# A change to a kernel

A Trainium2 kernel in raw Bass. Each change is traced through the code before it is run; then its result is given, and at the end why.

## The inputs

From the reference program:

~~~python
D_MODEL = 1024
BATCH = 1
SEQ = 256
DEPTH = 4
CTX_LEN = 256
GRID_W = 64
N_MIXERS = 3
WIDTH = D_MODEL
POOL_WINDOWS = (2, 4, 8, 16)
N_POOL_GROUPS = 4
POOL_GROUP = WIDTH // N_POOL_GROUPS
HEAD_DIM = 64
N_HEADS = WIDTH // HEAD_DIM
WIN_ROWS_MAX = 8
WIN_COLS = 16
CONV_WIDTH = 3
EPS = 1e-6
N_POOL_LAYERS = (DEPTH + 2) // 3
N_NA_LAYERS = (DEPTH + 1) // 3
N_CONV_LAYERS = DEPTH // 3
DEPTH_2 = 2
CHUNK = 64
D_HEAD = 64
QBLOCK = 128
ROPE_THETA = 10000.0
A_HEADS = 4
A_DV = 2 * D_HEAD
B_HEADS = 8
B_LOOKBACK = 8
B_BAND = (B_LOOKBACK + 1) * CHUNK
B_MAX_REL = 256
B_REL_SIZE = CHUNK + B_MAX_REL
C_HEADS = 4
C_DV = 2 * D_HEAD
N_BRANCH = 3
D_FF = 2816
A_QK = A_HEADS * 2 * D_HEAD
A_V = A_HEADS * A_DV
B_QKV = B_HEADS * D_HEAD
C_QK = C_HEADS * D_HEAD
C_V = C_HEADS * C_DV
SPLITS = (A_QK, A_QK, A_V, B_QKV, B_QKV, B_QKV, C_QK, C_QK, C_V, C_V, N_BRANCH * D_MODEL)
IN_COLS = sum(SPLITS)
_drawn_inputs = setup_inputs
def setup_inputs(seed=0):
    out = dict(first_inputs(seed))
    for name, value in second_inputs(seed + 1).items():
        if name != "x":
            out[name + "_2"] = value
    return out
def setup_inputs(seed=0):
    import zlib
    import numpy as np
    out = dict(_drawn_inputs(seed))
    spreads = {}
    factors = {'norm_g': 2.746,
     'na_rpb': 8.0,
     'conv_db': 8.0,
     'ffn1_norm_2': 3.905,
     'a_q_norm_2': 7.157,
     'a_k_norm_2': 6.998,
     'a_lambda_k1_2': 3.426,
     'a_subln_2': 13.165,
     'b_q_norm_2': 8.0,
     'b_k_norm_2': 8.0,
     'c_out_norm_2': 6.845,
     'ffn2_norm_2': 3.981,
     'b_rel_bias_2': 3.465}
    for name, (base, spread) in spreads.items():
        noise = np.random.default_rng([zlib.crc32(name.encode()), seed]).standard_normal(out[name].shape)
        drawn = base * np.exp(spread * noise) if base else spread * noise
        out[name] = __import__('jax').numpy.asarray(drawn.astype(out[name].dtype))
    for name, factor in factors.items():
        out[name] = (out[name] * factor).astype(out[name].dtype)
    return out
~~~

## The kernel

This version passes the check below. Parts that the changes do not touch are left out, as marked.

~~~python
from contextlib import ExitStack
import concourse.bass as bass
from concourse import mybir
F32 = mybir.dt.float32
F32R = mybir.dt.float32r
ALU = mybir.AluOpType
ACT = mybir.ActivationFunctionType
AX = mybir.AxisListType
P = 128
D = 1024
SEQ = 256
NT = SEQ // P
KC = D // P
EPS = 1e-6
DEPTH = 4
HD = 64
GRID_W = 64
NA_HEADS = 16
RPB_C = 31
RPB_HEAD = 15 * RPB_C
LAYERS = 2
FF = 2816
FF_PAIRS, FF_REST = 5, 256
# ... lines 24 to 30 left out
ADA_COLS = 6
ADA_FIRST = 4
ADA_PAIRED = 10
ADA_ORDER = (0, 2, 1, 3) + tuple(range(4, DEPTH * ADA_COLS))
ADA_AT = {"p0_in": {5: 4, 7: 5, 9: 6, 11: 7, 13: 8, 15: 9},
          "na_in": {5: 10, 7: 11, 9: 12, 11: 13, 13: 14, 15: 15, 17: 16, 19: 17},
          "cv_in": {5: 18, 9: 19, 13: 20, 26: 21}, "p3_in": {5: 22, 11: 23}}
ADA_SUMMED = (5, 7, 9) + tuple(range(10, DEPTH * ADA_COLS))
# ... lines 39 to 42 left out
C_COND, C_FFN1, C_MIX, C_FFN2, C_PSCALE, C_DW, C_DB, C_ADAB, C_NORMG = 0, 16, 32, 48, 64, 80, 104, 112, 208
NCOL = 240
AQ, AK, AV, BQ, BK, BV, CQ, CK, CV, CG, GATES = 0, 512, 1024, 1536, 2048, 2560, 3072, 3328, 3584, 4096, 4608
NA_COLS, NA_CTX, CTX_RES = 4096, 8192, 12288
POOL_COLS = 2048
# ... lines 48 to 50 left out
NA_ROW = 7680
# ... lines 52 to 64 left out
MIX_TURNS = ((AK, 4), (AK + 256, 6), (AQ, 0), (AQ + 256, 2), (BK, 12), (BK + 256, 14), (BQ, 8), (BQ + 256, 10), (CK, 18), (CQ, 16))
MIX_TURN_AT = {11: (0, 1), 13: (2, 3), 17: (4, 5), 19: (6, 7), 31: (8, 9)}
MIX_UNITS, MIX_SOFT, MIX_FIRST = 10, 8, 16
MIX_Y = {1: (41, 4, 8, 12), 0: (45, 6, 0, 4), 2: (49, 4, 16, 20)}
MERGED_BANK = (0, 1, 4, 5)
# ... lines 70 to 77 stand in the diff
G0, B0, GN = {}, {}, {}
_g = _b = 0
for _name, _ng, _nb in PLAN:
    G0[_name], B0[_name], GN[_name] = _g, _b, _ng
# ... lines 82 to 85 left out
def ada_of(stage, n):
    return {g - 4 * n: a for g, a in ADA_AT.get(stage, {}).items() if g // 4 == n}
# ... lines 88 to 90 left out
    def one(self, what):
        self.n += 1
        self.marks[self.name, what] = self.n
        return 1
    def count(self, what):
        return self.marks.get((self.name, what), 1)
def on(base, step, i):
    return base if i is None else i * step + base
def free(ap, dims, at=0):
    return bass.AP(ap.tensor, ap.offset + at, [list(ap.ap[0])] + [list(d) for d in dims])
def program(nc, I, out, marks):
    na_rows = nc.dram_tensor("na_rows", (GRID_W, NA_ROW), F32, kind="Internal").ap()
    rel_rows = nc.dram_tensor("rel_rows", (LAYERS, P, REL_PITCH), F32, kind="Internal").ap()
    with ExitStack() as ctx:
        def sb(name, shape, dt=F32):
            return ctx.enter_context(nc.sbuf_tensor(name, shape, dt))
        def sem(name):
            return ctx.enter_context(nc.semaphore(name))
        raw = sb("raw", [P, SLOTS, SLOT])
        w_hi = sb("w_hi", [P, SLOTS, SLOT], F32R)
# ... lines 111 to 121 stand in the diff
        na_mask = sb("na_mask", [P, SEQ])
        cols = sb("cols", [P, NCOL])
        mods = sb("mods", [P, DEPTH * 24, 2])
        gains = sb("gains", [P, DEPTH, 2, KC])
# ... lines 126 to 129 left out
        mix_cols = sb("mix_cols", [P, 8])
        lam = sb("lam", [P, 8])
        stat = sb("stat", [P, 64])
        rstat = sb("rstat", [P, 64])
        eps = sb("eps", [P, 1])
        warm = sb("warm", [P, 16])
# ... lines 136 to 141 stand in the diff
        raw_in = [sem(f"raw_in{s}") for s in range(SLOTS)]
        ada_in = [[sem(f"ada_in{u}{k}") for k in range(4)] for u in range(2)]
        ada_used, ada_turned, ada_read = sem("ada_used"), sem("ada_turned"), sem("ada_read")
# ... lines 145 to 147 left out
        group_used = sem("group_used")
        acc_free = [sem("acc_free0"), sem("acc_free1")]
        param_in, x_in, ctx_in, const_in = sem("param_in"), sem("x_in"), sem("ctx_in"), sem("const_in")
        bias_in = [sem("bias_in0"), sem("bias_in1")]
        scratch_in, rel_in = sem("scratch_in"), sem("rel_in")
        bias_masked = sem("bias_masked")
        table_in = sem("table_in")
# ... lines 155 to 157 left out
        pe_done, act_done, dve_done = sem("pe_done"), sem("act_done"), sem("dve_done")
        pe_s, act_s, dve_s, part_s = (Signal(x, n, marks) for x, n in ((pe_done, "pe"), (act_done, "act"), (dve_done, "dve"), (ada_part, "part")))
        def reads(b, i=None):
            return on(b // 2 + 2, 1, i)
# ... lines 162 to 169 left out
        def ada_sum(a, c, dims, at=0):
            return free(qt[:, 0:1, 0:1], dims, 16 * SEQ + 2 * P + (c if conditions(a) > 1 else a % 2) * 512 + at)
        def ada_bank(b, n, tiles):
            return bank_of_tile(b - 1, 3 - n if tiles > NT else 3)
        def bank_of_tile(b, t):
            return 2 * (b % 2) + t % 2 + 4 * (t // 2)
        def qk_lo_at(chunk):
            base, width = ((0, NA_COLS), (D, NA_COLS), (NA_CTX, 2048))[chunk // 8]
            return base + (chunk % 2) * width + (chunk % 8) // 2 * SEQ, width
        def qk_lo(chunk, rows, at, n):
            o, _ = qk_lo_at(chunk)
            return proj_r[rows, o + at:o + at + n]
        def qk_lo_pair(k):
            o, width = qk_lo_at(2 * k)
# ... lines 184 to 186 left out
        def na_rows_of(u, dims, at=0):
            where, o = ((full, 0), (full, 1024), (proj, CTX_RES))[u % 3]
# ... lines 189 to 202 left out
            return (1, 0, 1)[j // 4]
        def hidden_ready(engine, name, l, j):
# ... lines 205 to 211 stand in the diff
            else:
                engine.wait_ge(pe_done, pe_s.count(("sum", stage, t, nb)))
        def x_made(engine, stage, t, nb):
            if t == 1:
                engine.wait_ge(acc_free[(B0[stage] + nb) % 2], reads(B0[stage] + nb))
            else:
                engine.wait_ge(dve_done, dve_s.count(("x", stage, t, nb)))
# ... lines 219 to 226 left out
        def end_of(stage):
            return G0[stage] + GN[stage] - 1
        def pj(col, n, width, t=None, at=0, p0=0, p1=P):
            base = proj[p0:p1, 0:1]
            if t is None:
                return free(base, [[width, NT], [1, n]], at + col)
            return free(base, [[1, n]], at + t * width + col)
        block = ctx.enter_context(nc.Block())
        @block.sync
        def _(sp):
# ... lines 237 to 245 left out
            def ada_weights(a):
                v = I["ada_w"][ADA_ORDER[a] // ADA_COLS].rearrange("(c p) n -> p c n", p=P)
                for k in range(4):
                    before = a - 2 if a <= ADA_PAIRED else a - 1
# ... lines 250 to 408 left out
        def _(act):
            parts = [0]
            def split(n, i=None):
                for _ in range(n):
                    s = parts[0]
                    g = s
                    if g >= GROUPS:
                        return
                    act.wait_ge(raw_in[g % SLOTS], on(16 * (g // SLOTS + 1), 16, i))
                    act.activation(w_hi[:, g % SLOTS, :], raw[:, g % SLOTS, :],
                                   ACT.Copy).then_inc(hi_done, 1)
                    parts[0] += 1
            def load(dst, src, s):
                act.dma_start(dst, src).then_inc(s, 16)
# ... lines 423 to 442 left out
            def rms_halves(key, prev, t):
# ... lines 444 to 449 left out
                act.activation(rstat[:, t:t + 1], stat[:, 2 * t + 1:2 * t + 2], ACT.Sqrt, bias=stat[:, 8 + t:9 + t],
                               scale=1.0 / D).then_inc(act_done, act_s.one(("rms", key, t)))
# ... lines 452 to 506 left out
            def after_half(key, prev, k, gain):
# ... lines 508 to 510 left out
                rows_normed(key, 0)
                split(1)
# ... lines 513 to 525 stand in the diff
                    o = s * 1024 + nb * 512
# ... lines 527 to 533 stand in the diff
                        load(free(qt[:, 0:1, 0:1], [[1, D]]), bass.AP(I["final_g"].tensor, 0, [[0, P], [1, D]]), final_gain_in)
# ... lines 535 to 574 stand in the diff
                               ACT.Copy, scale=0.125 if k < 4 else 1.0).then_inc(act_done, act_s.one(("qk_hi", "na", k)))
            def na_z_high(k):
                act.wait_ge(dve_done, dve_s.count(("na_z", k)))
                act.wait_ge(group_used, end_of("na_in") + 1)
                act.activation(xt_hi[0][:, 2 * k:2 * k + 2, :], ps[:, NA_Z_BANK[k], :].rearrange("p (c n) -> p c n", c=2),
                               ACT.Copy).then_inc(act_done, act_s.one(("xhi", "naz", 0, k)))
            def na_gate(n):
                g = G0["na_in"] + 4 * n
                act.wait_ge(group_used, g + 4)
                act.activation(pj(3 * D + (n - 6) * 512, 512, NA_COLS), ps[:, 0:2, :], ACT.Tanh,
                               scale=0.5).then_inc(act_done, act_s.one(("na_tanh", n)))
# ... lines 586 to 708 left out
                def pair_of(n):
                    return ps[:, 2 * ((b + n) % 2):2 * ((b + n) % 2) + 2, :]
# ... lines 711 to 887 left out
        def _(pe):
            held, turned = {}, set()
            def read_out(bank):
                if bank in held:
                    reader, what = held.pop(bank)
                    pe.wait_ge(reader.sem, reader.count(what))
            def mm3(o, t, chunk, hi, lo, start, stop, s=None):
                s, at = t // 2 if s is None else s, slice((t % 2) * P, (t % 2 + 1) * P)
                h, c = xt_hi[s][:, chunk, at], xt_lo[s][:, chunk, at]
                pe.matmul(o, h, hi, start=start, stop=False)
                pe.matmul(o, h, lo, start=False, stop=False)
                return pe.matmul(o, c, hi, start=False, stop=stop)
            def bank_of(b, t):
                return 2 * (b % 2) + t % 2 + 4 * (t // 2)
            def weights(g, i=None):
                pe.wait_ge(lo_done, on(g + 1, 8, i))
                return g % SLOTS
            def ada_products(a, bank):
                for k in range(4):
                    pe.wait_ge(ada_in[ada_place(a)][k], ada_loads(a))
                    for c in range(2):
                        m = 2 * k + c
                        for j in range(4):
                            last = pe.matmul(ps[32 * j:32 * j + 32, bank, 0:P], cond[:, m, :],
                                             free(ada_slot(k, a), [[P, 4], [1, 32]], c * 512 + 32 * j), start=m == 0, stop=m == KC - 1)
                    last.then_inc(ada_used, 1)
            def ada_total(a, bank):
                n = conditions(a)
                pe.wait_ge(ada_used, 4 * a + 4)
                for j in range(4):
                    for c in range(n):
                        last = pe.matmul(ps[32 * j:32 * j + 32, bank, 0:P], pick[:, 1 - c:33 - c], ada_sum(a, c, [[P, 4], [1, 32]], 32 * j),
                                         start=c == 0, stop=c == n - 1)
                last.then_inc(ada_totalled, 1)
# ... lines 922 to 1034 left out
            def blocks(stage, n, nw, key, tiles=(0, 1)):
                g, b = G0[stage], B0[stage]
                ada = [ada_of(stage, j) for j in range(n)]
# ... lines 1038 to 1055 left out
            def last_chunks(stage, key, k0, k1, tiles, place, then, buf=None):
                g, b = G0[stage], B0[stage]
                turn_at = k0 + (1 if stage[0] in "fm" else 2)
                for t in tiles:
                    for nb in range(2):
                        for k in range(k0, k1):
# ... lines 1062 to 1066 left out
                                    x_made(pe, stage, 3, 1)
                                turn_tile(then, 0)
# ... lines 1069 to 1076 stand in the diff
                                last.then_inc(group_used, 1)
                        if t != tiles[-1] or nb == 0:
                            last.then_inc(pe_done, pe_s.one(("sum", stage, t, nb)))
            def turn(key, s, k, src, reader, first=0, bank=None):
                if bank is None:
                    bank = 4 + (k + first) % 4
                read_out(bank)
                for c in range(2):
                    for t in range(NT):
                        last = pe.transpose(ps[:, bank, c * SEQ + t * P:c * SEQ + (t + 1) * P], src(t, c), ident[:])
                last.then_inc(pe_done, pe_s.one(("tp", key, s, k)))
                held[bank] = reader
            def gates(key, l, s=0):
                for nb in range(2):
                    bank = gate_bank(key, s, nb)
                    read_out(bank)
                    for c in range(4):
                        col = mods[:, 24 * l + 16 + nb * 4 + c, s:s + 1]
                        last = pe.transpose(ps[:, bank, c * P:(c + 1) * P], free(col, [[0, P]]), ident[:])
                    last.then_inc(pe_done, pe_s.one(("gate", key, s, nb)))
# ... lines 1097 to 1115 stand in the diff
                                lo, hi = ((0, P + POOL_REACH), (P - POOL_REACH, SEQ))[t]
                                last = pe.matmul(ps[:, bank, c * SEQ + lo:c * SEQ + hi],
                                                 pj((2 * k + c) * P, P, POOL_COLS, t=t, at=s * 2 * POOL_COLS),
                                                 free(bias[:, 0:1], [[1, hi - lo]], k * 512 + t * SEQ + lo), start=t == 0, stop=t == 1,
# ... lines 1120 to 1158 stand in the diff
                                       w_lo[:, s, nb * 512:(nb + 1) * 512], k == 0, False)
                    if some[-1] == tiles[-1]:
# ... lines 1161 to 1172 stand in the diff
                    for k in range(4):
                        out_group(k, (2, 3))
                last_chunks(name + "_out", name + "z", 4, 8, (2, 3, 0, 1)[-2 * streams:], lambda k: k, "na" if streams > 1 else "f10")
# ... lines 1176 to 1396 left out
                        pe.wait_ge(reader.sem, reader.count(("qt", l, k)))
# ... lines 1398 to 1529 left out
        def _(dve):
# ... lines 1531 to 1537 left out
            dve.wait_ge(pe_done, pe_s.count("cols"))
            dve.tensor_copy(cols[:], ps[:, 4, 0:NCOL]).then_inc(dve_done, dve_s.one("cols"))
            dve.wait_ge(dve_done, dve_s.count("cols"))
            dve.wait_ge(act_done, act_s.count("cond"))
            def ada_block(a, bank):
                n, to = conditions(a), 4 * ADA_ORDER[a]
                if a in ADA_SUMMED:
                    dve.wait_ge(ada_totalled, ADA_SUMMED.index(a) + 1)
                else:
                    dve.wait_ge(ada_used, 4 * a + 4)
                if a > 1:
                    dve.wait_ge(ada_read, a - 1)
                dve.transpose(ps[:, bank, P:2 * P], ps[:, bank, 0:P]).then_inc(ada_turned, 1)
# ... lines 1551 to 1557 stand in the diff
                for c in range(n):
                    for m in range(KC):
                        k, half = m // 2, m % 2
                        w, scale = ada_slot(k, a)[:, half * 512:(half + 1) * 512], cond[:, m, c:c + 1]
                        if half == 0 and c == 0:
                            dve.wait_ge(ada_in[ada_place(a)][k], ada_loads(a))
                        if c + m:
                            before = (c, m - 1) if m else (c - 1, KC - 1)
                            if before[1] % 2 and before[0] == n - 1:
                                dve.wait_ge(ada_used, 4 * a + (before[1] + 1) // 2)
                            else:
                                dve.wait_ge(ada_part, part_s.count((a, *before)))
                        if m == 0:
                            last = dve.tensor_scalar(acc, w, scale, None, ALU.mult)
                        else:
                            to = acc if m < KC - 1 else ada_sum(a, c, [[1, 512]])
                            last = dve.scalar_tensor_tensor(out=to, in0=w, scalar=scale, in1=acc, op0=ALU.mult, op1=ALU.add)
                        if half and c == n - 1:
# ... lines 1576 to 1588 stand in the diff
            def ada_beside(stage, n, tiles):
                ada_sums(stage, n, tiles)
                ada_turns(stage, n, tiles)
# ... lines 1592 to 1596 left out
            def layer_gains(l):
                dve.wait_ge(ada_read, ADA_COLS * l + 4)
                for c in range(2 if l < 2 else 1):
                    dve.scalar_tensor_tensor(
                        out=gains[:, l, c, :], in0=mods[:, 24 * l + 8:24 * l + 16, c], scalar=1.0,
                        in1=cols[:, C_NORMG + 8 * l:C_NORMG + 8 * l + 8], op0=ALU.add, op1=ALU.mult).then_inc(dve_done, dve_s.one(("gains", l, c)))
                dve.wait_ge(dve_done, dve_s.count(("gains", l, 1 if l < 2 else 0)))
            def first_gains(half):
                dve.wait_ge(ada_read, 2 * half + 2)
# ... lines 1606 to 1625 left out
            def scaled_tile(key, t, scale, shift, half=None):
                n = KC // units_of(t)
                some = range(units_of(t)) if half is None else units_of_half(t, half)
# ... lines 1629 to 1637 left out
            def full_units(key, t, units, scale, shift):
                n = KC // units_of(t)
                for u in units:
# ... lines 1641 to 1644 left out
                    last.then_inc(dve_done, dve_s.one(("full", key, t, u)))
            def low_of_tile(key, t, u, n):
                dve.wait_ge(act_done, act_s.count(("xhi", key, t, u)))
                at = (slice(None), slice(u * n, (u + 1) * n), slice((t % 2) * P, (t % 2 + 1) * P))
                dve.tensor_tensor(xt_lo[t // 2][at], ps[:, turn_bank(key, t, u), 0:n * P].rearrange("p (c n) -> p c n", c=n),
                                  xt_hi[t // 2][at].bitcast(F32), ALU.subtract).then_inc(dve_done, dve_s.one(("xt", key, t, u)))
            def low_of_normed(key, t, gain, unit=None):
                for u in range(4) if unit is None else (unit,):
                    dve.wait_ge(act_done, act_s.count(("xhi", key, t, u)))
                    for f in (2 * u, 2 * u + 1):
                        last = dve.scalar_tensor_tensor(
                            out=xt_lo[0][:, f, t * P:(t + 1) * P], in0=ps[:, turn_bank(key, t, u), (f % 2) * P:(f % 2 + 1) * P],
                            scalar=cols[:, gain + f:gain + f + 1], in1=xt_hi[0][:, f, t * P:(t + 1) * P].bitcast(F32),
                            op0=ALU.mult, op1=ALU.subtract)
# ... lines 1659 to 1669 stand in the diff
                                         scalar=scale, in1=qk_hi[:, 2 * k:2 * k + 2, :].bitcast(F32), op0=ALU.mult,
                                         op1=ALU.subtract).then_inc(dve_done, dve_s.one(("qk_lo", key, k)))
            def pair_of(b, s=0):
                k = 4 * s + 2 * (b % 2)
                return ps[:, k:k + 2, :]
            def bank_of(b, t):
                return 2 * (b % 2) + t % 2 + 4 * (t // 2)
# ... lines 1677 to 1721 left out
            def after_half(key, prev, factor, gain):
# ... lines 1723 to 1730 left out
                x_made(dve, prev, 1, 1)
                normed(key, 1)
# ... lines 1733 to 1766 stand in the diff
                    ada_beside("na_in", n, 4)
                    if n == 5:
                        for k in NA_EARLY:
                            low_of_qk("na", k, 0.125 if k < 4 else 1.0)
                    dve.wait_ge(group_used, g + 4 * n + 3 + 1)
# ... lines 1772 to 1775 left out
                def values(u):
                    dve.wait_ge(pe_done, pe_s.count(("na_out", u)))
                    dve.tensor_copy(pj((u // 4) * SEQ + (u % 2) * P, P, NA_COLS, t=(u // 2) % 2),
                                    ps[:, na_out_bank(u), 0:P]).then_inc(dve_done, dve_s.one(("na_o", u)))
                def turned(u):
                    dve.wait_ge(pe_done, pe_s.count(("na_t", u, 0)))
                    if u >= 2:
                        dve.wait_ge(pe_done, pe_s.count(("na_out", u - 2)))
# ... lines 1784 to 1812 left out
                def z_low(k):
                    dve.wait_ge(act_done, act_s.count(("xhi", "naz", 0, k)))
                    dve.tensor_tensor(xt_lo[0][:, 2 * k:2 * k + 2, :], ps[:, NA_Z_BANK[k], :].rearrange("p (c n) -> p c n", c=2),
                                      xt_hi[0][:, 2 * k:2 * k + 2, :].bitcast(F32), ALU.subtract)\
                       .then_inc(dve_done, dve_s.one(("xt", "naz", 0, k)))
# ... lines 1818 to 1861 left out
                def z_made(n):
                    dve.wait_ge(group_used, g + 4 * n + 3 + 1)
                    dve.wait_ge(acc_free[(b + n - 1) % 2], reads(b + n - 1))
                    dve.tensor_tensor(rows_of(n - 1), rows_of(n - 1), pair_of(b + n), ALU.mult).then_inc(acc_free[(b + n) % 2], 1)
# ... lines 1866 to 1895 left out
                    dve.tensor_tensor(v, v, free(proj[:, 0:1], [[1, 512]], CONV_Y + k * 512), ALU.mult)                       .then_inc(dve_done, dve_s.one(("full", "cvp", 0, k)))
# ... lines 1897 to 2311 left out
    first = np.clip(c[:P, None] - 8, 0, GRID_W - 16)
# ... lines 2313 to 2336 left out
    for _ in range(2):
# ... lines 2338 to 2343 left out
~~~

## The check

Each version is built for the chip and then run in the instruction-level simulator with its race detector on. The run must end, and the outputs must be finite and agree with the reference within bounds. A version can fail by a data race, a semaphore race, a deadlock, NaN or inf, wrong values, a read of memory that it has not written, or a refusal by the build. The simulator fills memory that was never written with NaN and refuses most reads of bytes that still belong to an earlier tile.

## Change 1, to the kernel above

~~~diff
--- before.py
+++ after.py
@@ -70,8 +70,8 @@
 MIX_SCRATCH, MIX_DECAY = GATES, GATES + 2560
 MIX_STAT = (16, 0, 48, 32)
 Y_STAT = 48
-PLAN = [("p0_in", 16, 4), ("p0_grp", 2, 2), ("p0_out", 8, 2), ("na_in", 32, 8), ("na_out", 8, 2),
-        ("cv_in", 32, 8), ("cv_out", 8, 2), ("p3_in", 16, 4), ("p3_grp", 2, 2), ("p3_out", 8, 2)]
+PLAN = [("p0_in", 16, 4), ("p0_grp", 2, 0), ("p0_out", 8, 2), ("na_in", 32, 8), ("na_out", 8, 2),
+        ("cv_in", 32, 8), ("cv_out", 8, 2), ("p3_in", 16, 4), ("p3_grp", 2, 0), ("p3_out", 8, 2)]
 for _l in range(LAYERS):
     PLAN += [(f"f1_in{_l}", 44, 11), (f"f1_down{_l}", 22, 2), (f"mix_in{_l}", 60, 15), (f"branch{_l}", 12, 6),
              (f"mix_out{_l}", 8, 2), (f"f2_in{_l}", 44, 11), (f"f2_down{_l}", 22, 2)]
@@ -111,11 +111,11 @@
         w_lo = nc.alloc_sbuf_tensor_at("w_lo", [P, SLOTS, SLOT], F32R, offset=nc.lookup_mloc(raw).addr)
         xt_hi = [sb("xt_hi", [P, KC, SEQ], F32R)]
         xt_lo = [sb("xt_lo", [P, KC, SEQ], F32R)]
+        qt = sb("qt", [P, 24, SEQ])
         full = sb("full", [P, 2048])
         x_res = sb("x_res", [P, NT, D])
         proj = sb("proj", [P, NT * IN_COLS])
         bias = sb("bias", [P, 3072])
-        qt = sb("qt", [P, 24, SEQ])
         pt = sb("pt", [P, 2048])
         ident = sb("ident", [P, P])
         diag_mask = sb("diag_mask", [P, 2 * P])
@@ -136,6 +136,8 @@
         where = nc.lookup_mloc(qt).addr
         xt_hi.append(nc.alloc_sbuf_tensor_at("xt_hi_ctx", [P, KC, SEQ], F32R, offset=where))
         xt_lo.append(nc.alloc_sbuf_tensor_at("xt_lo_ctx", [P, KC, SEQ], F32R, offset=where + KC * SEQ * 4))
+        assert where == nc.lookup_mloc(xt_hi[0]).addr + 2 * KC * SEQ * 4 and nc.lookup_mloc(xt_lo[0]).addr == where - KC * SEQ * 4
+        xt_both = nc.alloc_sbuf_tensor_at("xt_both", [P, 4 * KC, SEQ], F32R, offset=nc.lookup_mloc(xt_hi[0]).addr)
         qk_hi = nc.alloc_sbuf_tensor_at("qk_hi", [P, 24, SEQ], F32R, offset=where)
         proj_r = nc.alloc_sbuf_tensor_at("proj_r", [P, NT * IN_COLS], F32R, offset=nc.lookup_mloc(proj).addr)
         ps = ctx.enter_context(nc.psum_tensor("ps", [P, 8, 512], F32))
@@ -205,7 +207,24 @@
             b = B0[f"{name}_in{l}"] + (2 * (j // 2) + 1 if j < 2 * FF_PAIRS else 2 * FF_PAIRS)
             engine.wait_ge(acc_free[b % 2], reads(b))
         def gate_bank(key, s, nb):
-            return nb if key[0] == "p" and s == 0 else 4 + nb
+            return nb if key == "p3" else 4 + 2 * s + nb
+        def pooled_bank(streams, k, s):
+            return s if streams > 1 else (4, 6, 5, 7)[k]
+        def pool_features(f, streams):
+            if streams > 1:
+                return 4 + f % 4, [[1, 512]]
+            return pooled_bank(1, f // 2, 0), [[1, 512]]
+        def pool_gate(f, streams, n=512):
+            width = SEQ * streams
+            per = 1024 // width
+            return free(proj[:, 0:1], [[1, n]], f // per * POOL_COLS + D + f % per * width)
+        def both_streams(chunk, low=False):
+            return free(xt_both[:, KC * low + chunk, 0:1], [[2 * KC * SEQ, 2], [1, SEQ]])
+        def grouped(engine, name, f):
+            if f in (3, 7):
+                engine.wait_ge(group_used, G0[name + "_grp"] + f // 4 + 1)
+            else:
+                engine.wait_ge(pe_done, pe_s.count(("gp", name, f)))
         def sum_made(engine, stage, t, nb):
             if t == 1 and nb == 1:
                 engine.wait_ge(group_used, end_of(stage) + 1)
@@ -513,13 +532,6 @@
                 high_of_normed(key, 0, prev, gain)
                 rms_halves(key, prev, 1)
                 high_of_normed(key, 1, prev, gain)
-            def high_of_psum(key, s, n, slot0=0, last=None, first=0):
-                for k in range(n):
-                    act.wait_ge(pe_done, pe_s.count(("tp", key, s, k)))
-                    if last is not None:
-                        act.wait_ge(group_used, last + 1)
-                    act.activation(xt_hi[s][:, slot0 + 2 * k:slot0 + 2 * k + 2, :], ps[:, 4 + (k + first) % 4, :].rearrange(
-                        "p (c n) -> p c n", c=2), ACT.Copy).then_inc(act_done, act_s.one(("xhi", key, s, k)))
             def gate_rows(key, s=0):
                 for nb in range(2):
                     act.wait_ge(pe_done, pe_s.count(("gate", key, s, nb)))
@@ -527,7 +539,27 @@
                     act.activation(pt[:, o:o + 512], ps[:, gate_bank(key, s, nb), :], ACT.Copy).then_inc(act_done, act_s.one(("gate", key, s, nb)))
             def pool_layer(name, j, streams):
                 g, b = G0[name + "_in"], B0[name + "_in"]
-                for n in range(4):
+                def pooled_high(k):
+                    for s in range(streams):
+                        act.wait_ge(pe_done, pe_s.count(("tp", name + "d", s, k)))
+                        act.wait_ge(group_used, g + 12 + k + 1)
+                        act.activation(xt_hi[s][:, 2 * k:2 * k + 2, :], ps[:, pooled_bank(streams, k, s), :].rearrange("p (c n) -> p c n", c=2),
+                                       ACT.Copy).then_inc(act_done, act_s.one(("xhi", name + "d", s, k)))
+                def gate_silu(n, q):
+                    bk = 2 * ((b + n) % 2) + 4 * q
+                    return act.activation(pool_gate(4 * (n - 2) + 2 * q, streams, 1024), ps[:, bk:bk + 2, :], ACT.Silu)
+                def high_of_z(f):
+                    act.wait_ge(dve_done, dve_s.count(("full", name + "z", f)))
+                    grouped(act, name, f | 1)
+                    bank, _ = pool_features(f, streams)
+                    scale = cols[:, C_PSCALE + 8 * j + f:C_PSCALE + 8 * j + f + 1]
+                    if streams > 1:
+                        act.activation(both_streams(f), ps[:, bank, :].rearrange("p (s n) -> p s n", s=2), ACT.Copy,
+                                       scale=scale).then_inc(act_done, act_s.one(("xhi", name + "z", f)))
+                    else:
+                        act.activation(xt_hi[0][:, f, :], ps[:, bank, f % 2 * SEQ:(f % 2 + 1) * SEQ], ACT.Copy,
+                                       scale=scale).then_inc(act_done, act_s.one(("xhi", name + "z", f)))
+                for n in range(3):
                     if streams == 1 and n == 0:
                         split(1)
                         load(free(bias[:, 0:1], [[1, 2048]]), I["bands"], table_in)
@@ -535,40 +567,42 @@
                         split(3)
                     else:
                         split(4 if n else 2)
-                    if n == 2 and streams > 1:
-                        load(na_rows[:, 0:NA_HEADS * RPB_HEAD], bass.AP(I["na_rpb"].tensor, 0, [[0, GRID_W], [1, NA_HEADS * RPB_HEAD]]),
-                             scratch_in)
-                    if n >= 2:
+                    if n == 2:
+                        if streams > 1:
+                            load(na_rows[:, 0:NA_HEADS * RPB_HEAD], bass.AP(I["na_rpb"].tensor, 0, [[0, GRID_W], [1, NA_HEADS * RPB_HEAD]]),
+                                 scratch_in)
                         act.wait_ge(group_used, g + 4 * n + 3 + 1)
-                        for s in range(streams):
-                            bk = 4 * s + 2 * ((b + n) % 2)
-                            ins = act.activation(pj(D + (n - 2) * 512, 512, POOL_COLS, at=s * 2 * POOL_COLS),
-                                                 ps[:, bk:bk + 2, :], ACT.Silu)
-                        ins.then_inc(acc_free[(b + n) % 2], 1)
-                for s in range(streams):
-                    high_of_psum(name + "d", s, 4, last=end_of(name + "_in"))
+                        for q in range(streams):
+                            last = gate_silu(2, q)
+                        last.then_inc(acc_free[b % 2], 1)
+                pooled_high(0)
                 split(2)
-                def high_of_z(s, k):
-                    act.wait_ge(pe_done, pe_s.count(("tp", name + "z", s, k)))
-                    act.wait_ge(group_used, end_of(name + "_grp") + 1)
-                    for c in range(2):
-                        f = 2 * k + c
-                        last = act.activation(xt_hi[s][:, f, :], ps[:, 4 + k, c * SEQ:(c + 1) * SEQ], ACT.Copy,
-                                              scale=cols[:, C_PSCALE + 8 * j + f:C_PSCALE + 8 * j + f + 1])
-                    last.then_inc(act_done, act_s.one(("xhi", name + "z", s, k)))
-                high_of_z(0, 0)
-                high_of_z(0, 1)
-                gate_rows(name, 0)
-                high_of_z(0, 2)
-                high_of_z(0, 3)
+                pooled_high(1)
+                split(2)
+                pooled_high(2)
                 if streams > 1:
+                    act.wait_ge(group_used, g + 16)
+                    gate_silu(3, 1).then_inc(act_done, act_s.one(("silu", name)))
+                    pooled_high(3)
+                    gate_silu(3, 0).then_inc(acc_free[(b + 1) % 2], 1)
+                    high_of_z(0)
                     split(1)
-                    for k in range(4):
-                        high_of_z(1, k)
+                    high_of_z(1)
+                    high_of_z(2)
+                    split(1)
+                    for f in range(3, 8):
+                        high_of_z(f)
+                    gate_rows(name, 0)
                     gate_rows(name, 1)
-                    split(3)
                 else:
-                    split(4)
+                    gate_rows(name, 0)
+                    act.wait_ge(group_used, g + 16)
+                    pooled_high(3)
+                    gate_silu(3, 0).then_inc(acc_free[(b + 1) % 2], 1)
+                    split(2)
+                    for f in range(8):
+                        high_of_z(f)
+                split(4)
             def na_high(k):
                 act.wait_ge(pe_done, pe_s.count(("tp", "naq", 0, k)))
                 act.activation(qk_hi[:, 2 * k:2 * k + 2, :], ps[:, NA_TURN_BANK[k], :].rearrange("p (c n) -> p c n", c=2),
@@ -1069,8 +1103,7 @@
                             if t == tiles[0] and nb == 0:
                                 pe.wait_ge(lo_done, g + k + 1)
                                 if k % 2 == 0:
-                                    for st in range(len(tiles) // 2):
-                                        pe.wait_ge(dve_done, dve_s.count(("xt", key, st, k // 2)))
+                                    pe.wait_ge(dve_done, dve_s.count(("xt", key, 0, k // 2)))
                             last = mm3(ps[:, bank_of(b + nb, t), :], t, place(k), w_hi[:, s, nb * 512:(nb + 1) * 512],
                                        w_lo[:, s, nb * 512:(nb + 1) * 512], False, k == k1 - 1, buf)
                             if t == tiles[-1] and nb == 1:
@@ -1097,19 +1130,46 @@
                     held[bank] = (act_s, ("gate", key, s, nb))
             def pool_layer(name, l, streams):
                 tiles = range(2 * streams)
-                blocks(name + "_in", 4, 512, name, tiles)
-                bi = B0[name + "_in"]
-                if l:
-                    pe.wait_ge(table_in, 16)
-                    pe.wait_ge(ada_read, DEPTH * ADA_COLS)
-                else:
-                    pe.wait_ge(const_in, 64)
-                    pe.wait_ge(ada_read, max(ADA_AT["p0_in"].values()) + 1)
-                for s in range(streams):
+                stage = name + "_in"
+                gi, bi = G0[stage], B0[stage]
+                blocks(stage, 2, 512, name, tiles)
+                def streams_product(o, weights_of, chunk, start, stop):
+                    high, low = (both_streams(chunk), both_streams(chunk, True)) if streams > 1 else (xt_hi[0][:, chunk, :], xt_lo[0][:, chunk, :])
+                    pe.matmul(o, weights_of(w_hi), high, start=start, stop=False, skip_group_check=True)
+                    pe.matmul(o, weights_of(w_lo), high, start=False, stop=False, skip_group_check=True)
+                    return pe.matmul(o, weights_of(w_hi), low, start=False, stop=stop, skip_group_check=True)
+                def feature_block(n, between={}):
+                    b, g, ada, before = bi + n, gi + 4 * n, ada_of(stage, n), max(ada_of(stage, n - 1).values(), default=None)
+                    pe.wait_ge(acc_free[b % 2], reads(b - 2))
                     for k in range(4):
-                        bank = 4 + k
-                        if streams > 1 and s == 0 and k in (0, 2):
-                            pe.wait_ge(acc_free[(bi + 2 + k // 2) % 2], reads(bi + 2 + k // 2))
+                        s = weights(g + k)
+                        if k in ada and ada[k] not in ADA_SUMMED:
+                            if streams > 1:
+                                pe.wait_ge(acc_free[(b - 1) % 2], reads(b - 1))
+                            if min(ada) < k:
+                                pe.wait_ge(ada_read, ada[k])
+                            ada_products(ada[k], bank_of(b - 1, 3))
+                        for j in range(4):
+                            if before is not None and (k, j) == ((0, 2) if streams > 1 else (1, 0)):
+                                pe.wait_ge(ada_read, before + 1)
+                            if streams > 1 and (k, j) == (3, 3):
+                                for i, a in enumerate(ada.values()):
+                                    if a in ADA_SUMMED:
+                                        ada_total(a, ada_bank(b, i, 4))
+                            o = ps[:, bank_of(b, j), :] if streams > 1 else ps[:, bank_of(b, j // 2), j % 2 * SEQ:(j % 2 + 1) * SEQ]
+                            for c in range(2):
+                                first = k == 0 and c == 0 and (streams > 1 or j % 2 == 0)
+                                last = streams_product(o, lambda w: w[:, s, c * 512 + j * P:c * 512 + (j + 1) * P], 2 * k + c, first, k == 3 and c == 1)
+                        last.then_inc(group_used, 1)
+                        if k in between:
+                            between[k]()
+                    if streams == 1:
+                        for i, a in enumerate(ada.values()):
+                            if a in ADA_SUMMED:
+                                ada_total(a, ada_bank(b, i, 2))
+                def pooled(k):
+                    for s in range(streams):
+                        bank = pooled_bank(streams, k, s)
                         read_out(bank)
                         for c in range(2):
                             for t in range(NT):
@@ -1120,39 +1180,56 @@
                                                  skip_group_check=True)
                         last.then_inc(pe_done, pe_s.one(("tp", name + "d", s, k)))
                         held[bank] = (dve_s, ("xt", name + "d", s, k))
-                g, b = G0[name + "_grp"], B0[name + "_grp"]
-                for h in range(2):
-                    s = weights(g + h)
-                    pe.wait_ge(acc_free[(bi + 2 + h) % 2], reads(bi + 2 + h))
-                    for t in tiles:
-                        if t % 2 == 0:
-                            pe.wait_ge(dve_done, dve_s.count(("xt", name + "d", t // 2, 2 * h + 1)))
-                        if t == NT and h == 0:
-                            for bank in range(4, 8):
-                                read_out(bank)
-                        for pg in range(2):
-                            for c in range(2):
-                                w = slice(pg * 512 + c * 256, pg * 512 + c * 256 + 256)
-                                last = mm3(ps[:, bank_of(b + h, t), pg * 256:pg * 256 + 256], t, 2 * (2 * h + pg) + c,
-                                           w_hi[:, s, w], w_lo[:, s, w], c == 0, c == 1)
-                    last.then_inc(group_used, 1)
-                def turn_z(s, k):
-                    turn(name + "z", s, k, lambda t, c: pj((2 * k + c) * P, P, POOL_COLS, t=t, at=s * 2 * POOL_COLS),
-                         (dve_s, ("xt", name + "z", s, k)))
-                pe.wait_ge(acc_free[b % 2], reads(b))
-                turn_z(0, 0)
-                turn_z(0, 1)
-                gates(name, l)
-                pe.wait_ge(acc_free[(b + 1) % 2], reads(b + 1))
-                turn_z(0, 2)
-                turn_z(0, 3)
+                def first_pooled():
+                    pe.wait_ge(acc_free[bi % 2], reads(bi + 2))
+                    if streams > 1:
+                        pe.wait_ge(const_in, 64)
+                    else:
+                        pe.wait_ge(table_in, 16)
+                        pe.wait_ge(ada_read, DEPTH * ADA_COLS)
+                    pooled(0)
+                def third_pooled():
+                    pooled(2)
+                    if streams == 1:
+                        gates(name, l)
+                feature_block(2)
+                feature_block(3, {0: first_pooled, 1: lambda: pooled(1), 2: third_pooled, 3: lambda: pooled(3)})
+                g = G0[name + "_grp"]
+                for f in range(8):
+                    k = f // 2
+                    if f % 4 == 0:
+                        s = weights(g + f // 4)
+                    if f % 2 == 0:
+                        for st in range(streams):
+                            pe.wait_ge(dve_done, dve_s.count(("xt", name + "d", st, k)))
+                    bank, _ = pool_features(f, streams)
+                    if streams > 1:
+                        if f == 0:
+                            pe.wait_ge(ada_read, max(ADA_AT["p0_in"].values()) + 1)
+                        if f == 2:
+                            pe.wait_ge(act_done, act_s.count(("silu", name)))
+                        read_out(bank)
+                        o = ps[:, bank, :]
+                    else:
+                        if f % 2 == 0:
+                            read_out(bank)
+                        o = ps[:, bank, f % 2 * SEQ:(f % 2 + 1) * SEQ]
+                    for c in range(2):
+                        at = k % 2 * 512 + c * SEQ + f % 2 * P
+                        last = streams_product(o, lambda w: w[:, s, at:at + P], 2 * k + c, c == 0, c == 1)
+                    if f in (3, 7):
+                        last.then_inc(group_used, 1)
+                    else:
+                        last.then_inc(pe_done, pe_s.one(("gp", name, f)))
+                    held[bank] = (dve_s, ("xt", name + "z", 0, k) if f % 2 else ("xte", name, f))
                 go, bo = G0[name + "_out"], B0[name + "_out"]
-                read_out(0)
-                read_out(1)
+                pe.wait_ge(acc_free[(bi + 1) % 2], reads(bi + 3))
+                for bank in range(4):
+                    read_out(bank)
                 def out_group(k, some):
                     s = weights(go + k) if some[0] == 0 else (go + k) % SLOTS
-                    if k % 2 == 0:
-                        pe.wait_ge(dve_done, dve_s.count(("xt", name + "z", some[0] // 2, k // 2)))
+                    if some[0] == 0:
+                        pe.wait_ge(dve_done, dve_s.count(("xt", name + "z", 0, k // 2) if k % 2 else ("xte", name, k)))
                     for t in some:
                         for nb in range(2):
                             last = mm3(ps[:, bank_of(bo + nb, t), :], t, k, w_hi[:, s, nb * 512:(nb + 1) * 512],
@@ -1161,12 +1238,8 @@
                         last.then_inc(group_used, 1)
                 for k in range(4):
                     out_group(k, (0, 1))
-                    if streams > 1:
-                        if k < 2:
-                            turn_z(1, 2 * k)
-                            turn_z(1, 2 * k + 1)
-                        if k == 2:
-                            gates(name, l, 1)
+                    if streams > 1 and k in (1, 2):
+                        gates(name, l, k - 1)
                 if streams > 1:
                     for bank in range(4, 8):
                         read_out(bank)
@@ -1551,7 +1624,7 @@
                 dve.wait_ge(ada_turned, a + 1)
                 dve.tensor_tensor(mods[:, to:to + 4, 0:n], free(ps[:, bank, 0:1], [[32, 4], [1, n]], P),
                                   free(cols[:, 0:1], [[1, 4], [0, n]], C_ADAB + to), ALU.add).then_inc(ada_read, 1)
-            def ada_summed(a, bank):
+            def ada_summed(a, bank, between=None):
                 acc, n = ps[:, bank, :], conditions(a)
                 dve.wait_ge(ada_read, a - 1)
                 dve.wait_ge(ada_used, 4 * a)
@@ -1576,13 +1649,15 @@
                             last.then_inc(ada_used, 1)
                         else:
                             last.then_inc(ada_part, part_s.one((a, c, m)))
-            def ada_sums(stage, n, tiles):
+                    if c == 0 and between is not None:
+                        between()
+            def ada_sums(stage, n, tiles, between=None):
                 b, some = B0[stage] + n, list(ada_of(stage, n).values())
                 if some:
                     dve.wait_ge(acc_free[(b - 1) % 2], reads(b - 1))
                 for i, a in enumerate(some):
                     if a in ADA_SUMMED:
-                        ada_summed(a, ada_bank(b, i, tiles))
+                        ada_summed(a, ada_bank(b, i, tiles), between)
             def ada_turns(stage, n, tiles):
                 for i, a in enumerate(ada_of(stage, n).values()):
                     ada_block(a, ada_bank(B0[stage] + n, i, tiles))
@@ -1659,11 +1734,6 @@
                     last.then_inc(dve_done, dve_s.one(("xt", key, t, u)))
             def modulated(l):
                 return (lambda s, f: gains[:, l, s, f:f + 1]), (lambda s, f: mods[:, 24 * l + f, s:s + 1])
-            def low_of_psum(key, s, n, slot0=0, first=0):
-                for k in range(n):
-                    dve.wait_ge(act_done, act_s.count(("xhi", key, s, k)))
-                    dve.tensor_tensor(xt_lo[s][:, slot0 + 2 * k:slot0 + 2 * k + 2, :], ps[:, 4 + (k + first) % 4, :].rearrange(
-                        "p (c n) -> p c n", c=2), xt_hi[s][:, slot0 + 2 * k:slot0 + 2 * k + 2, :].bitcast(F32), ALU.subtract).then_inc(dve_done, dve_s.one(("xt", key, s, k)))
             def low_of_qk(key, k, scale):
                 dve.wait_ge(act_done, act_s.count(("qk_hi", key, k)))
                 dve.scalar_tensor_tensor(out=qk_lo_pair(k), in0=ps[:, NA_TURN_BANK[k], :].rearrange("p (c n) -> p c n", c=2),
@@ -1733,34 +1803,47 @@
                 low_of_normed(key, 1, gain)
             def pool_layer(name, l, j, streams):
                 g, b = G0[name + "_in"], B0[name + "_in"]
-                for n in range(4):
+                def pooled_low(k):
+                    for s in range(streams):
+                        dve.wait_ge(act_done, act_s.count(("xhi", name + "d", s, k)))
+                        dve.tensor_tensor(xt_lo[s][:, 2 * k:2 * k + 2, :], ps[:, pooled_bank(streams, k, s), :].rearrange("p (c n) -> p c n", c=2),
+                                          xt_hi[s][:, 2 * k:2 * k + 2, :].bitcast(F32), ALU.subtract).then_inc(dve_done, dve_s.one(("xt", name + "d", s, k)))
+                def z_made(f):
+                    grouped(dve, name, f)
+                    dve.wait_ge(acc_free[(b + f // 4) % 2], reads(b + 2 + f // 4))
+                    bank, _ = pool_features(f, streams)
+                    v = ps[:, bank, :] if streams > 1 else ps[:, bank, f % 2 * SEQ:(f % 2 + 1) * SEQ]
+                    dve.tensor_tensor(v, v, pool_gate(f, streams, SEQ * streams), ALU.mult).then_inc(dve_done, dve_s.one(("full", name + "z", f)))
+                def z_low(f):
+                    dve.wait_ge(act_done, act_s.count(("xhi", name + "z", f)))
+                    bank, _ = pool_features(f, streams)
+                    scale = cols[:, C_PSCALE + 8 * j + f:C_PSCALE + 8 * j + f + 1]
+                    if streams > 1:
+                        last = dve.scalar_tensor_tensor(out=both_streams(f, True), in0=ps[:, bank, :].rearrange("p (s n) -> p s n", s=2), scalar=scale,
+                                                        in1=both_streams(f).bitcast(F32), op0=ALU.mult, op1=ALU.subtract)
+                    else:
+                        last = dve.scalar_tensor_tensor(out=xt_lo[0][:, f, :], in0=ps[:, bank, f % 2 * SEQ:(f % 2 + 1) * SEQ], scalar=scale,
+                                                        in1=xt_hi[0][:, f, :].bitcast(F32), op0=ALU.mult, op1=ALU.subtract)
+                    last.then_inc(dve_done, dve_s.one(("xt", name + "z", 0, f // 2) if f % 2 else ("xte", name, f)))
+                for n in range(3):
                     ada_beside(name + "_in", n, 2 * streams)
                     if n < 2:
                         dve.wait_ge(group_used, g + 4 * n + 3 + 1)
                         for s in range(streams):
                             last = dve.tensor_copy(pj(n * 512, 512, POOL_COLS, at=s * 2 * POOL_COLS), pair_of(b + n, s))
                         last.then_inc(acc_free[(b + n) % 2], 1)
-                for s in range(streams):
-                    low_of_psum(name + "d", s, 4)
-                g2, b2 = G0[name + "_grp"], B0[name + "_grp"]
-                for h in range(2):
-                    dve.wait_ge(group_used, g2 + h + 1)
-                    dve.wait_ge(acc_free[(b + 2 + h) % 2], reads(b + 2 + h))
-                    for s in range(streams):
-                        at = s * 2 * POOL_COLS
-                        last = dve.tensor_tensor(pj(h * 512, 512, POOL_COLS, at=at), pair_of(b2 + h, s),
-                                                 pj(D + h * 512, 512, POOL_COLS, at=at), ALU.mult)
-                    last.then_inc(acc_free[(b2 + h) % 2], 1)
-                for s in range(streams):
-                    for k in range(4):
-                        dve.wait_ge(act_done, act_s.count(("xhi", name + "z", s, k)))
-                        for c in range(2):
-                            f = 2 * k + c
-                            last = dve.scalar_tensor_tensor(
-                                out=xt_lo[s][:, f, :], in0=ps[:, 4 + k, c * SEQ:(c + 1) * SEQ],
-                                scalar=cols[:, C_PSCALE + 8 * j + f:C_PSCALE + 8 * j + f + 1], in1=xt_hi[s][:, f, :].bitcast(F32),
-                                op0=ALU.mult, op1=ALU.subtract)
-                        last.then_inc(dve_done, dve_s.one(("xt", name + "z", s, k)))
+                pooled_low(0)
+                ada_sums(name + "_in", 3, 2 * streams, lambda: pooled_low(1))
+                if streams == 1:
+                    pooled_low(1)
+                pooled_low(2)
+                ada_turns(name + "_in", 3, 2 * streams)
+                pooled_low(3)
+                for f in range(8):
+                    z_made(f)
+                    if f:
+                        z_low(f - 1)
+                z_low(7)
             def na_layer():
                 g, b = G0["na_in"], B0["na_in"]
                 for n in range(6):
~~~

### Trace

1. The diff, hunk by hunk.
- `PLAN`: `p0_grp` and `p3_grp` keep 2 weight groups and drop from 2 accumulator blocks to 0.
- `qt` moves directly behind `xt_lo`. `xt_both` [P,32,256] F32R overlays `xt_hi`, `xt_lo` and the context pair, with an assert.
- Helpers: `gate_bank`, `pooled_bank`, `pool_features`, `pool_gate`, `both_streams`, `grouped`.
- ACT: `high_of_psum` is removed. `pool_layer` is rewritten with `pooled_high`, `gate_silu` and a per-feature `high_of_z`.
- PE: `last_chunks` waits only on stream 0. `feature_block` computes the gates feature-major. `pooled` runs between weight groups, and grouped products go straight to feature-major PSUM. `turn_z` is gone.
- DVE: `ada_summed` gets a `between` hook. `low_of_psum` is removed; `pooled_low`, `z_made` and `z_low` are new.

2. Does the block count keep parity? The p0_in blocks are 0..3 and p0_out becomes 4,5 instead of 6,7. Removing two keeps even starts, and one increment per parity disappears along with each `reads` step. The p3 start is 4+0+2+8+2+8+2 = 26, even. Consistent.

3. Is the overlay right? Chunks 0-7 are hi, 8-15 lo, 16-23 context hi, 24-31 context lo. `both_streams` steps 2*KC*SEQ = 4096 elements, which is 16 chunks. The assert pins `xt_hi`, `xt_lo` and `qt` as adjacent. `ada_sum` starts at 16*SEQ + 256 in `qt`, past the context pair.

4. Feature block with two streams, b = bi+2: banks 0,1,4,5, one per j, start at k=0, c=0. The AdaLN banks are 7 (a=6) and 6 (a=7). Block bi+3 uses 2,3,6,7, and at (0,2) it waits `ada_read` 8 before touching 6. Its own a=8 goes to bank 5 and a=9 to bank 4, after `acc_free` for bi+2. With one stream, j=0 starts the bank and j=1 writes with start false onto cleared bits, so it overwrites. Both cases are sound.

5. Gate layout: two streams, f=0 at D, f=2 at 2048+D, f=4 at 4096+D, f=6 at 6144+D, 1024 long each. For block bi+2, with q=1 the silu reads banks 4,5, which hold j=2,3. One stream: f=0 at D, f=4 at 2048+D. The `z_made` reads use the same function. The silu output is [P,1024] against a [P,2,512] input. The element counts are equal; whether the builder wants equal shapes is not shown.

6. Are `xt` bytes overwritten too early? `pooled_high(k)` waits `group_used` g+12+k+1, meaning block 3 has finished with chunks 2k and 2k+1. `pooled_low(k)` follows its `xhi` signal. Closed.

7. Could ACT, which splits the weights, starve PE? For p0 the splits total 2+4+4+2+2+1+1+4 = 20 after, and 2+4+4+4+2+1+3 = 20 before. For p3 both totals are 22. In p0 `gate_rows(name, 1)` needs out group 2, index 20, so 21 splits, with 16 plus the starting lead issued; a lead of 5 suffices. The stage has 26 groups and issues 20, which points to a lead of 6. The prologue is left out, so this stays an inference.

8. DVE hook: `ada_sums(..., 3, ...)` waits `ada_used` 36, given by the PE products of a=8 at k=1. PE's pooled(1) needs only `pooled_low(0)`, issued earlier. pooled(2) needs `pooled_low(1)`, run in the hook after c=0. `ada_total(9)` waits for 40, reached after the hook. No cycle.

9. Removed waits: for p0, PE f=0 waits `ada_read` 10 before bank 4, and f=2 waits `("silu", name)` before bank 6. Out banks 0-3 wait `reads(bi+3)` and `read_out`. Stream-0-only waits in `last_chunks` suffice, because one `z_low` writes both streams. Gate banks 4-7 are released through `held`.

10. Grouped products with one stream (p3). `pool_features` gives `pooled_bank(1, f // 2, 0)`, so f=0 and f=1 share bank 4, f=2 and f=3 share bank 6, then 5 and 7. PE calls `read_out(bank)` only `if f % 2 == 0`, then signals `("gp", name, 0)` and goes on to f=1 in bank 4, columns 256-511. What does DVE wait for? `grouped(dve, name, f)` with f=0 waits for f=0 alone, and `acc_free` `reads(b+2)` arrived earlier. Then `dve.tensor_tensor(v, v, ...)` reads and writes bank 4, columns 0-255.

11. Does anything else order PE's f=1 before that? DVE's preceding work is `pooled_low(3)`, which depends on PE's pooled(3), issued before f=0. PE's f=1 waits for nothing from DVE. Neither order is forced. ACT does take the care: `grouped(act, name, f | 1)`. The Trainium skill's PSUM page says any two of TensorE, ScalarE and VectorE on one bank and quadrant at once raise a collision, even at disjoint columns.

12. The same bank has a second pair. After `("full", name+"z", 0)`, ACT's `high_of_z(0)` reads columns 0-255 of bank 4 while DVE goes directly to `z_made(1)`, which reads and writes columns 256-511. `z_made(1)` waits only on PE f=1 and `acc_free`, never on `xhi` 0. This recurs for every even f. With two streams f and f+1 have different banks, and PE calls `read_out(bank)` before f+4 takes the bank of f, so p0 is free of it. The replaced code finished a whole bank before handing it on.

13. Can the overlap occur in time? DVE reaches `z_made(0)` after one ACT copy and one subtraction, while PE runs twelve matmuls of 256 columns, so PE against DVE is possible. ACT against DVE is nearly built in, since one signal releases the first while the second issues next.

14. Weighing: addresses, layouts, counts and waits in p0 hold on the printed lines. The fault is in p3: unordered accesses to one PSUM bank, DVE `z_made` against PE f|1 and against ACT `high_of_z`. The columns are disjoint, so values would stay right if bank conflicts were not tracked; that is the remaining route to a pass. The forecast is a bank conflict reported as a race.

Verdict before the run: it fails with a data race (chance of passing: 40 in 100).

### Result

The version read memory that it had not written, or went out of bounds.

~~~text
RuntimeError: Attempt to read data for sbuf tensor xt_both_52 (id: 35) accessed memory that's potentially conflicting with
  - xt_hi (line 106, 
~~~

## Trying a fix

The message, cut after its first conflicting name, says a read through `xt_both_52` met bytes of `xt_hi`. In `p0_in`, norm code such as `low_of_tile` fills `xt_hi[s]` and `xt_lo[s]`; `feature_block(2)` then reads the same addresses through `both_streams`, a view of `xt_both`. Step 3 proved the arithmetic, 16 chunks between streams, but equal addresses do not make the bytes belong to the reading tensor. The line that set this off is the separate `xt_both` allocation. The slip recurs in reverse: `high_of_z` and `z_low` write through `both_streams`, while `mm3` reads `xt_hi[s]` and `xt_lo[s]`. A repair must give writers and readers one tensor. Making all four buffers slices of `xt_both` covers both directions; changing single uses would leave the other direction.

~~~diff
--- before.py
+++ after.py
@@ -135,8 +135,8 @@
         warm = sb("warm", [P, 16])
         where = nc.lookup_mloc(qt).addr
-        xt_hi.append(nc.alloc_sbuf_tensor_at("xt_hi_ctx", [P, KC, SEQ], F32R, offset=where))
-        xt_lo.append(nc.alloc_sbuf_tensor_at("xt_lo_ctx", [P, KC, SEQ], F32R, offset=where + KC * SEQ * 4))
         assert where == nc.lookup_mloc(xt_hi[0]).addr + 2 * KC * SEQ * 4 and nc.lookup_mloc(xt_lo[0]).addr == where - KC * SEQ * 4
         xt_both = nc.alloc_sbuf_tensor_at("xt_both", [P, 4 * KC, SEQ], F32R, offset=nc.lookup_mloc(xt_hi[0]).addr)
+        xt_hi = [xt_both[:, 2 * s * KC:(2 * s + 1) * KC, :] for s in range(2)]
+        xt_lo = [xt_both[:, (2 * s + 1) * KC:(2 * s + 2) * KC, :] for s in range(2)]
         qk_hi = nc.alloc_sbuf_tensor_at("qk_hi", [P, 24, SEQ], F32R, offset=where)
         proj_r = nc.alloc_sbuf_tensor_at("proj_r", [P, NT * IN_COLS], F32R, offset=nc.lookup_mloc(proj).addr)
~~~

Every printed write and read of the four buffers now goes through `xt_both`, at the same addresses, so both directions of the conflict close without more memory or a new wait. The buffers become access patterns, which left-out lines must accept where they used tensors; slicing them further is ordinary. The heavier risk is a second fault hidden so far: the shared PSUM banks of `p3` from steps 10 to 13. A pass is somewhat more likely than not. Chance of passing: 62 in 100.

The patched version failed with a data race.

~~~text
PsumBankConflict: PSUM bank conflict (core 0): DVE READ(ps) and the earlier PE WRITE(ps) both use PSUM bank 4, partitions 0-31, and nothing orders them: the earlier instruction is PE instruction #3094 and engine DVE is only synchronized with PE instructions through #3088. Two engines may not access one 2048-byte PSUM bank within the same 32-partition quadrant at the same time, reads included and whether or not their bytes overlap (here partitions 0-127 on PE and 0-127 on DVE): the bank is one single-ported RAM per partition and the hardware does not arbitrate. On trn2 the NEFF runs to completion and NRT reports TRAINIUM_NC_ERROR_TYPE_PSUM_COLLISION (NRT_EXEC_COMPLETED_WITH_ERR, code 1004), a colliding read can return corrupted data and a colliding Activation or DVE write is mostly dropped; measured for every pairing of a PE write, an Activation read or write and a DVE read or write in one block, clean across quadrants and across banks. Order the two with a semaphore wait, or put them on different banks. (neuron-cc's scheduler fences such pairs, in a pass concourse does not run; Tile 
~~~

### A second try, on top of the first

The first fault is gone: no `xt_both` read is refused, and the bank conflict that it hid now shows, the one that steps 10 and 11 found. DVE's READ of bank 4 is ordered only behind PE #3088, while the earlier PE WRITE is #3094. Each feature takes six matmuls, so the numbers fit f=0 ending at #3088 and f=1 at #3094: `grouped(dve, name, f)` lets `z_made(0)` start while f=1 still writes bank 4. The message's tail is cut. The same slip stands twice more with one stream: `high_of_z(f)` beside `z_made(f + 1)`, and `high_of_z(f + 1)` beside `z_low(f)`. A repair must hand a bank over only when its pair of features is finished; waiting on `f | 1` in all three places does so and keeps the layout.

~~~diff
--- before.py
+++ after.py
@@ -550,5 +550,5 @@
                     return act.activation(pool_gate(4 * (n - 2) + 2 * q, streams, 1024), ps[:, bk:bk + 2, :], ACT.Silu)
                 def high_of_z(f):
-                    act.wait_ge(dve_done, dve_s.count(("full", name + "z", f)))
+                    act.wait_ge(dve_done, dve_s.count(("full", name + "z", f if streams > 1 else f | 1)))
                     grouped(act, name, f | 1)
                     bank, _ = pool_features(f, streams)
@@ -1810,5 +1810,5 @@
                                           xt_hi[s][:, 2 * k:2 * k + 2, :].bitcast(F32), ALU.subtract).then_inc(dve_done, dve_s.one(("xt", name + "d", s, k)))
                 def z_made(f):
-                    grouped(dve, name, f)
+                    grouped(dve, name, f if streams > 1 else f | 1)
                     dve.wait_ge(acc_free[(b + f // 4) % 2], reads(b + 2 + f // 4))
                     bank, _ = pool_features(f, streams)
@@ -1816,5 +1816,5 @@
                     dve.tensor_tensor(v, v, pool_gate(f, streams, SEQ * streams), ALU.mult).then_inc(dve_done, dve_s.one(("full", name + "z", f)))
                 def z_low(f):
-                    dve.wait_ge(act_done, act_s.count(("xhi", name + "z", f)))
+                    dve.wait_ge(act_done, act_s.count(("xhi", name + "z", f if streams > 1 else f | 1)))
                     bank, _ = pool_features(f, streams)
                     scale = cols[:, C_PSCALE + 8 * j + f:C_PSCALE + 8 * j + f + 1]
~~~

In `p3` a bank now passes whole from PE to `z_made`, to `high_of_z`, to `z_low`. The loop issues `z_made(f + 1)` before `z_low(f)`, so an even f finds its partner already issued, and PE's eight products wait for none of these steps: no cycle. `p0` keeps its waits. No count changes, since every signal stays. What remains is a further fault behind this one, in left-out lines or in the later `p3` values; a pass is likely. Chance of passing: 80 in 100.

The patched version passed the check.

The run confirms both patches together under the check; the patched version was not run on a chip. The last patch cures the shared-bank fault. The three waits were not tested singly. The first try's account of `p0_in` rests partly on left-out lines: `low_of_tile` writes only `xt_lo`, and the lines that fill `xt_hi` before `feature_block(2)` are not printed. Given up in `p3`: starting an even feature's multiply, copy or subtraction before its partner is through the stage ahead. "A repair must hand a bank over only when its pair of features is finished" is too strong: the message also allows different banks.

## Why change 1 failed

The simulator refuses most reads of bytes that belong to an earlier tile; that this extends to aliases, so that for most reads bytes must be read under the name that last wrote them, is inferred from the first message and borne out when the patched naming cleared it. Before the change, writers and `mm3` both used `xt_hi[s]` and `xt_lo[s]`. By the code's addresses, this fault alone would hand a chip the right bytes, so the first patch changes names and quiets the check only.

The second fault has its own rule, in the second message and in the Trainium skill's PSUM page: two engines need an order within one bank and 32-partition quadrant, whichever columns they touch. The replaced code kept it by passing on whole banks, through `group_used` and one `xhi` signal per pair of features.

The trace in hindsight. Step 3 has the right figures but stopped short. It asked "Is the overlay right?" and closed on chunk numbers and the adjacency assert. It assumed that correct addresses suffice and never asked under which name the bytes had been written. Step 6 then named `pooled_high` and `pooled_low` as writers without setting `xt_hi[s]` beside the `xt_both` in `both_streams`. Step 14 carried that gap into its weighing: it declared the p0 addresses and layouts sound and placed the fault in p3 alone, as a race.

Steps 10 and 11 were right about a fault that the first one hid: once the naming was mended, the check reported PE against DVE on bank 4. Step 12's pair, ACT against DVE, was never reported by itself, but the printed waits leave it unordered in the same way, and the patched version orders it too. Step 14's doubt whether bank conflicts are tracked is settled: they are, though the columns are disjoint.

To carry over. When a change adds an alias over existing SBUF tensors, list for each read through it, or through the old names, the name under which those bytes were last written; matching addresses alone do not satisfy this simulator. When it puts two results in one PSUM bank, order the engines by the bank and the 32-partition quadrant, not by the columns, or use different banks.
